# Order of the first index-query rotation and the index-key evacuation on VectorE in layer 1

A Trainium2 kernel in raw Bass, reviewed for correctness before it was run.

## The reference

~~~python
import math
import jax, jax.numpy as jnp
from jax import lax
import numpy as np
D_MODEL = 2048
BATCH = 1
SEQ = 256
DEPTH = 2
N_MIXERS = 2
N_HEADS = 16
HEAD_DIM = D_MODEL // N_HEADS
DSA_KV_HEADS = 4
DSA_GROUP = N_HEADS // DSA_KV_HEADS
IDX_HEADS = 16
IDX_DIM = 128
TOPK_MAX = 256
Q_BLOCK = 128
D_FF = 5632
CONV_WIDTH = 3
ROPE_THETA = 10000.0
NORM_EPS = 1e-6
N_A_LAYERS = (DEPTH + 1) // 2
N_B_LAYERS = DEPTH // 2
DSA_Q_COLS = N_HEADS * HEAD_DIM
DSA_KV_COLS = DSA_KV_HEADS * HEAD_DIM
DSA_QI_COLS = IDX_HEADS * IDX_DIM
DSA_KI_COLS = IDX_DIM
DSA_WI_COLS = IDX_HEADS
DSA_IN_COLS = DSA_Q_COLS + 2 * DSA_KV_COLS + DSA_QI_COLS + DSA_KI_COLS + DSA_WI_COLS
kernel_name = "hybrid_stickbreaking_dsa_convffn"
def _rmsnorm(x, g):
    xf = x.astype(jnp.float32)
    y = xf * lax.rsqrt(jnp.mean(xf * xf, axis=-1, keepdims=True) + NORM_EPS)
    return (y * g.astype(jnp.float32)).astype(x.dtype)
def _rope_tables(seq_len, dim):
    inv_freq = 1.0 / (ROPE_THETA ** (jnp.arange(0, dim, 2, dtype=jnp.float32) / dim))
    ang = jnp.arange(seq_len, dtype=jnp.float32)[:, None] * inv_freq[None, :]
    return jnp.cos(ang), jnp.sin(ang)
def _rope(x, cos, sin):
    half = x.shape[-1] // 2
    shp = (x.shape[1],) + (1,) * (x.ndim - 3) + (half,)
    c = cos.reshape(shp).astype(x.dtype)
    s = sin.reshape(shp).astype(x.dtype)
    x1, x2 = x[..., :half], x[..., half:]
    return jnp.concatenate([x1 * c - x2 * s, x2 * c + x1 * s], axis=-1)
def _stick_breaking_attention(h, w_qkv, w_o):
    B, S, _ = h.shape
    qkv = (h @ w_qkv).reshape(B, S, 3, N_HEADS, HEAD_DIM)
    q = qkv[:, :, 0].transpose(0, 2, 1, 3)
    k = qkv[:, :, 1].transpose(0, 2, 1, 3)
    v = qkv[:, :, 2].transpose(0, 2, 1, 3)
    nb = S // Q_BLOCK
    q_blocks = q.reshape(B, N_HEADS, nb, Q_BLOCK, HEAD_DIM).transpose(2, 0, 1, 3, 4)
    s_pos = jnp.arange(S)
    scale = 1.0 / math.sqrt(HEAD_DIM)
    def one_block(args):
        qb, bi = args
        t_pos = bi * Q_BLOCK + jnp.arange(Q_BLOCK)
        z = jnp.einsum('bhtd,bhsd->bhts', qb, k).astype(jnp.float32) * scale
        mask = (s_pos[None, :] < t_pos[:, None])[None, None]
        neg_log_1m_beta = jnp.where(mask, jax.nn.softplus(z), 0.0)
        between = lax.cumsum(neg_log_1m_beta, axis=3, reverse=True) - neg_log_1m_beta
        log_a = jax.nn.log_sigmoid(z) - between
        a = jnp.where(mask, jnp.exp(log_a), 0.0)
        return jnp.einsum('bhts,bhsd->bhtd', a.astype(v.dtype), v)
    out = lax.map(one_block, (q_blocks, jnp.arange(nb)))
    out = out.transpose(1, 0, 3, 2, 4).reshape(B, S, N_HEADS * HEAD_DIM)
    return out @ w_o
def _dsa_attention(h, w_in, q_norm_g, k_norm_g, ik_norm_g, w_o):
    B, S, _ = h.shape
    proj = h @ w_in
    o0 = DSA_Q_COLS
    o1 = o0 + DSA_KV_COLS
    o2 = o1 + DSA_KV_COLS
    o3 = o2 + DSA_QI_COLS
    o4 = o3 + DSA_KI_COLS
    q = proj[..., :o0].reshape(B, S, N_HEADS, HEAD_DIM)
    k = proj[..., o0:o1].reshape(B, S, DSA_KV_HEADS, HEAD_DIM)
    v = proj[..., o1:o2].reshape(B, S, DSA_KV_HEADS, HEAD_DIM)
    qi = proj[..., o2:o3].reshape(B, S, IDX_HEADS, IDX_DIM)
    ki = proj[..., o3:o4]
    wi = proj[..., o4:]
    cos, sin = _rope_tables(S, HEAD_DIM)
    q = _rope(_rmsnorm(q, q_norm_g), cos, sin)
    k = _rope(_rmsnorm(k, k_norm_g), cos, sin)
    cos_i, sin_i = _rope_tables(S, IDX_DIM)
    qi = _rope(qi, cos_i, sin_i)
    ki = _rope(_rmsnorm(ki, ik_norm_g), cos_i, sin_i)
    topk = min(TOPK_MAX, S // 4)
    nb = S // Q_BLOCK
    q_b = q.reshape(B, nb, Q_BLOCK, N_HEADS, HEAD_DIM).swapaxes(0, 1)
    qi_b = qi.reshape(B, nb, Q_BLOCK, IDX_HEADS, IDX_DIM).swapaxes(0, 1)
    wi_b = wi.reshape(B, nb, Q_BLOCK, IDX_HEADS).swapaxes(0, 1)
    s_pos = jnp.arange(S)
    b_idx = jnp.arange(B)[:, None, None]
    idx_scale = 1.0 / math.sqrt(IDX_DIM)
    head_w_scale = 1.0 / math.sqrt(IDX_HEADS)
    attn_scale = 1.0 / math.sqrt(HEAD_DIM)
    def one_block(args):
        qb, qib, wib, bi = args
        t_pos = bi * Q_BLOCK + jnp.arange(Q_BLOCK)
        logits = jnp.einsum('bthe,bse->bths', qib, ki).astype(jnp.float32) * idx_scale
        score = jnp.einsum('bths,bth->bts', jax.nn.relu(logits),
                           wib.astype(jnp.float32)) * head_w_scale
        admissible = (s_pos[None, :] <= t_pos[:, None])[None]
        score = jnp.where(admissible, score, -jnp.inf)
        _, sel = lax.top_k(score, topk)
        k_sel = k[b_idx, sel]
        v_sel = v[b_idx, sel]
        valid = sel <= t_pos[None, :, None]
        qg = qb.reshape(B, Q_BLOCK, DSA_KV_HEADS, DSA_GROUP, HEAD_DIM)
        s = jnp.einsum('btgrd,btkgd->btgrk', qg, k_sel).astype(jnp.float32) * attn_scale
        s = jnp.where(valid[:, :, None, None, :], s, -jnp.inf)
        p = jax.nn.softmax(s, axis=-1)
        o = jnp.einsum('btgrk,btkgd->btgrd', p.astype(v.dtype), v_sel)
        return o.reshape(B, Q_BLOCK, N_HEADS * HEAD_DIM)
    out = lax.map(one_block, (q_b, qi_b, wi_b, jnp.arange(nb)))
    out = out.swapaxes(0, 1).reshape(B, S, N_HEADS * HEAD_DIM)
    return out @ w_o
def _conv_ffn(h, w_up, conv_w, conv_b, w_down):
    u = h @ w_up
    S = u.shape[1]
    up = jnp.pad(u, ((0, 0), (CONV_WIDTH - 1, 0), (0, 0)))
    c = conv_b
    for j in range(CONV_WIDTH):
        c = c + up[:, j:j + S] * conv_w[j]
    gate, val = jnp.split(c, 2, axis=-1)
    return (jax.nn.silu(gate) * val) @ w_down
def setup_inputs(seed: int = 0) -> dict:
    key = jax.random.key(seed)
    ks = jax.random.split(key, 16)
    f32 = jnp.float32
    def nrm(k, shape, fan_in):
        return jax.random.normal(k, shape, f32) * (fan_in ** -0.5)
    def gain(k, shape):
        return 1.0 + 0.02 * jax.random.normal(k, shape, f32)
    return {
        "x": jax.random.normal(ks[0], (BATCH, SEQ, D_MODEL), f32),
        "attn_norm_g": gain(ks[1], (DEPTH, D_MODEL)),
        "ffn_norm_g": gain(ks[2], (DEPTH, D_MODEL)),
        "sb_w_qkv": nrm(ks[3], (N_A_LAYERS, D_MODEL, 3 * N_HEADS * HEAD_DIM), D_MODEL),
        "sb_w_o": nrm(ks[4], (N_A_LAYERS, N_HEADS * HEAD_DIM, D_MODEL), N_HEADS * HEAD_DIM),
        "dsa_w_in": nrm(ks[5], (N_B_LAYERS, D_MODEL, DSA_IN_COLS), D_MODEL),
        "dsa_q_norm_g": gain(ks[6], (N_B_LAYERS, HEAD_DIM)),
        "dsa_k_norm_g": gain(ks[7], (N_B_LAYERS, HEAD_DIM)),
        "dsa_ik_norm_g": gain(ks[8], (N_B_LAYERS, IDX_DIM)),
        "dsa_w_o": nrm(ks[9], (N_B_LAYERS, N_HEADS * HEAD_DIM, D_MODEL), N_HEADS * HEAD_DIM),
        "ffn_w_up": nrm(ks[10], (DEPTH, D_MODEL, 2 * D_FF), D_MODEL),
        "ffn_conv_w": nrm(ks[11], (DEPTH, CONV_WIDTH, 2 * D_FF), CONV_WIDTH),
        "ffn_conv_b": 0.01 * jax.random.normal(ks[12], (DEPTH, 2 * D_FF), f32),
        "ffn_w_down": nrm(ks[13], (DEPTH, D_FF, D_MODEL), D_FF),
    }
def reference(x, attn_norm_g, ffn_norm_g, sb_w_qkv, sb_w_o, dsa_w_in, dsa_q_norm_g,
              dsa_k_norm_g, dsa_ik_norm_g, dsa_w_o, ffn_w_up, ffn_conv_w, ffn_conv_b,
              ffn_w_down):
    for i in range(DEPTH):
        h = _rmsnorm(x, attn_norm_g[i])
        j = i // N_MIXERS
        if i % N_MIXERS == 0:
            mix = _stick_breaking_attention(h, sb_w_qkv[j], sb_w_o[j])
        else:
            mix = _dsa_attention(h, dsa_w_in[j], dsa_q_norm_g[j], dsa_k_norm_g[j],
                                 dsa_ik_norm_g[j], dsa_w_o[j])
        x = x + mix
        h = _rmsnorm(x, ffn_norm_g[i])
        x = x + _conv_ffn(h, ffn_w_up[i], ffn_conv_w[i], ffn_conv_b[i], ffn_w_down[i])
    return x
_drawn_inputs = setup_inputs
def setup_inputs(seed=0):
    import zlib
    import numpy as np
    out = dict(_drawn_inputs(seed))
    spreads = {}
    factors = {'dsa_q_norm_g': 8.0, 'dsa_k_norm_g': 8.0, 'dsa_ik_norm_g': 3.512, 'ffn_conv_b': 3.808}
    for name, (base, spread) in spreads.items():
        noise = np.random.default_rng([zlib.crc32(name.encode()), seed]).standard_normal(out[name].shape)
        drawn = base * np.exp(spread * noise) if base else spread * noise
        out[name] = __import__('jax').numpy.asarray(drawn.astype(out[name].dtype))
    for name, factor in factors.items():
        out[name] = (out[name] * factor).astype(out[name].dtype)
    return out
~~~

## The kernel before

This version passed the check below.

Parts that the change does not touch are left out, as marked.

~~~python
from contextlib import ExitStack
import numpy as np
import concourse.bass as bass
from concourse import mybir
F32 = mybir.dt.float32
F32R = mybir.dt.float32r
ALU = mybir.AluOpType
ACT = mybir.ActivationFunctionType
AX = mybir.AxisListType
P = 128
D = 2048
T = 256
KT = D // P
FF = 5632
FT = FF // P
NH = 16
PAIRS = NH // 2
KVH = 4
TOPK = min(256, T // 4)
TI = TOPK
TOPK_STEPS = 2 * (2 + 2 * (TOPK // 8) - 1 + 8)
EPS = 1e-6
ATT_SCALE = float(P) ** -0.5
WI_SCALE = float(P) ** -0.5 * float(NH) ** -0.5
BIG = 1e30
PIECE = 1024
HALF = PIECE // 2
RING = 4
QKV0 = PAIRS * 12
DUOS = (PAIRS - 2) // 2
L0_LAST = QKV0 - 12
WO = 4 * 8
UPG = FF // 512
UP = UPG * 16
DN = 4 * (FT // 2)
# ... lines 36 to 42 left out
BASE_WO = (QKV0, L1_Q + 4 * PAIRS)
NPIECES = BASE_WO[1] + WO + UP + DN
GROUPS = 4 + 2 * UPG + 4
V_GAIN = 0
V_CONV = 4 * KT
V_DSA = V_CONV + 2 * UPG * 32
NV = V_DSA + 3
C_TRI, C_ONE, C_AVG, C_ID, C_SBM, C_CM, C_COS, C_SIN = 0, 128, 256, 384, 512, 640, 1024, 1280
NC = 1536
ZN = 2 * (T + P)
Z1 = 2 * T
def build(nc, x_in, w_all, vecs_in, consts_in, out):
    with ExitStack() as ctx:
        def sb(name, shape, dt=F32, to=ctx):
            return to.enter_context(nc.sbuf_tensor(name, shape, dt))
        def sem(name):
            return ctx.enter_context(nc.semaphore(name))
        psum = ctx.enter_context(nc.psum_tensor("psum", [P, 8, 512], F32))
# ... lines 61 to 165 left out
        THREE = ((0, 0), (0, 1), (1, 0))
# ... lines 167 to 587 left out
        def _(dve):
# ... lines 589 to 786 left out
                        softplus_sum(j)
                        softplus_low(j)
                        v_low(DUOS + 1, [(T, psum[:, 4, st * T:(st + 1) * T]) for st in range(2)])
            l0_first()
            with dve.Fori(0, DUOS) as i:
                l0_two(i)
            l0_last()
            def l0_tail(e):
                if e == 1:
                    l0_aw_lo(PAIRS - 1)
                if e == 3:
                    l0_out(PAIRS - 1)
            out_groups(BASE_WO[0], 8, 1, 0, l0_tail)
            def conv_scalars(layer, i, val, k, j):
                return vecs[:, bass.ds(V_CONV + layer * UPG * 32 + times(i, 32) + val * 16 + k * 4 + j, 1)]
            def up_slot(layer, i, e):
                val = int(e >= 15)
                u = 2 * UPG * layer + 2 * i + val
                f = UPG * layer + i
                if e in (7, 15):
                    dve.wait_ge(ub_copied, u + 1)
                    dve.tensor_tensor(part[:, :, :], psum[:, 4 * val:4 * val + 4, 0:T], part[:, :, :], ALU.add).then_inc(acc_free, 1)
                    dve.wait_ge(acc_free, GROUPS * layer + 4 + 2 * i + val + 1)
                    dve.tensor_tensor(upad[:, :, 2:T + 2], part[:, :, :], over_heads(rs[:, 0:T], 4), ALU.mult).then_inc(up_scaled, 1)
                if e in (9, 17):
                    dve.wait_ge(tap0, u + 1)
                    for j, done in ((1, tap1), (2, tap2)):
                        for k in range(4):
                            last = dve.scalar_tensor_tensor(out=conv[:, k, :], in0=upad[:, k, j:j + T], scalar=conv_scalars(layer, i, val, k, j),
                                                            in1=conv[:, k, :], op0=ALU.mult, op1=ALU.add)
                        last.then_inc(done, 1)
                        dve.wait_ge(done, u + 1)
                if e == 18:
                    dve.wait_ge(silu_ready, f + 1)
                    dve.tensor_tensor(gates[:, :, :], gates[:, :, :], conv[:, :, :], ALU.mult).then_inc(gated, 1)
                if e == 20:
                    dve.wait_ge(h_hi, f + 1)
                    dst = hid[:, bass.ds(4 * i, 4), :]
                    dve.tensor_tensor(dst[:, :, T:2 * T], gates[:, :, :], f32(dst[:, :, 0:T]), ALU.subtract).then_inc(h_ready, 1)
            def mlp_layer(layer):
                base = BASE_WO[layer] + WO
                m = 1 + 2 * layer
                if layer == 0:
                    dve.wait_ge(pads_zero, 1)
                    dve.wait_ge(vecs_in_s, 16)
                for e in range(7):
                    if e == 1:
                        norm(m, 3)
                    split(base + e + RING)
                    if e == 4:
                        recip(m)
                        dve.wait_ge(rs_ready, m + 1)
                with dve.Fori(0, UPG) as i:
                    for e in range(7, 23):
                        split(base + e + RING, i, 16)
                        up_slot(layer, i, e)
                out_groups(base + UP, FT // 2, 2 + 2 * layer, 7)
            mlp_layer(0)
            def evac_index(B, bank0):
                n = T - TI
                dve.wait_ge(rb_copied, B + 1)
                dve.tensor_tensor(tu[:, :, TI:T], psum[:, bank0:bank0 + 2, 0:n], tu[:, :, TI:T], ALU.add).then_inc(rb_sum, 1)
            def evac(B, bank0, nh, nb, u=tu):
                dve.wait_ge(rb_copied, B + 1)
                dve.tensor_tensor(u[:, 0:nh, :], psum[:, bank0:bank0 + nh, 0:T], u[:, 0:nh, :], ALU.add).then_inc(rb_sum, 1)
                dve.wait_ge(rb_sum, B + 1)
                dve.tensor_tensor(u[:, 0:nh, :], u[:, 0:nh, :], over_heads(rs[:, 0:T], nh), ALU.mult).then_inc(rb_u, 1)
            def rope_index(B, after):
                n = T - TI
                dve.wait_ge(rb_sum, B + 1)
                dve.tensor_tensor(ra[:, :, TI:T], tu[:, :, TI:T], cos_t[:, TI:T].unsqueeze(1).to_broadcast([P, 2, n]), ALU.mult)
                for lo, hi in ((0, P // 2), (P // 2, 0)):
                    last = dve.tensor_tensor(rb[hi:hi + P // 2, :, TI:T], tu[lo:lo + P // 2, :, TI:T],
                                             sin_t[lo:lo + P // 2, TI:T].unsqueeze(1).to_broadcast([P // 2, 2, n]), ALU.mult)
                last.then_inc(terms, 1)
                dve.wait_ge(terms, B + 1)
                if after is not None:
                    dve.wait_ge(*after)
                dve.tensor_tensor(qr[:, :, TI:T], ra[:, :, TI:T], rb[:, :, TI:T], ALU.add).then_inc(qr_ready, 1)
            def rope(B, nh, nb, c_t, s_t, dst, after=None, parts=("cos", "sin", 1), u=tu):
                if "cos" in parts:
                    dve.wait_ge(rb_u, nb + 1)
                    dve.tensor_tensor(ra[:, 0:nh, :], u[:, 0:nh, :], over_heads(c_t, nh), ALU.mult)
                if "sin" in parts:
                    for lo, hi in ((0, P // 2), (P // 2, 0)):
                        last = dve.tensor_tensor(rb[hi:hi + P // 2, 0:nh, :], u[lo:lo + P // 2, 0:nh, :],
                                                 s_t[lo:lo + P // 2, :].unsqueeze(1).to_broadcast([P // 2, nh, T]), ALU.mult)
                    last.then_inc(terms, 1)
                    dve.wait_ge(terms, B + 1)
                    dve.tensor_tensor(ra[:, 0:nh, :], ra[:, 0:nh, :], rb[:, 0:nh, :], ALU.add).then_inc(roped, 1)
                if 1 in parts:
                    if after is not None:
                        dve.wait_ge(*after)
                    dve.wait_ge(roped, nb + 1)
                    dve.wait_ge(rsn_ready, nb + 1)
                    dve.tensor_tensor(dst, ra[:, 0:nh, :], rsn[:, 0:nh, :], ALU.mult).then_inc(qr_ready, 1)
            def rope_prev(B, kind, nb=None, parts=("cos", "sin", 1)):
                if kind == "ki":
                    rope(B, 1, nb, rope_c[:, 2, :], rope_s[:, 2, :], ki[:, :].unsqueeze(1), u=tki)
                elif kind == "qi":
                    first = isinstance(B, int) and B == 0
                    rope_index(B, None if first else (lg_ready, B - 1))
                elif kind == "k":
                    rope(B, 2, nb, rope_c[:, 1, :], rope_s[:, 1, :], k_all[:, 2 * (B - 9):2 * (B - 9) + 2, :])
                else:
                    after = (lg_ready, 8) if isinstance(B, int) and B == 11 else (s_ready, B - 11)
                    rope(B, 2, nb, rope_c[:, 0, :], rope_s[:, 0, :], qr[:, :, :], after, parts)
            def add_scores(t):
                dve.wait_ge(rl_ready, t + 1)
                for h in range(2):
                    dve.wait_ge(sc_half if h else sc_ready, t + 1)
                    for th in range(2):
                        c = slice(at[th], at[th] + width[th])
                        last = dve.scalar_tensor_tensor(out=score[:, c], in0=rl[:, h, c], scalar=wi_s[:, th, bass.ds(2 * t + h, 1)],
                                                        in1=score[:, c], op0=ALU.mult, op1=ALU.add)
                    last.then_inc(sc_ready if h else sc_half, 1)
            step = [0]
            def both(op):
                for th in (1, 0):
                    if step[0] >= 2:
                        dve.wait_ge(topk_s, step[0] - 1)
                    op(th, slice(at[th], at[th] + width[th])).then_inc(topk_s, 1)
                    step[0] += 1
            def mask_scores():
                dve.wait_ge(sc_ready, PAIRS + 1)
                both(lambda th, c: dve.tensor_tensor(score[:, c], score[:, c], cmask[:, c], ALU.add))
                both(lambda th, c: dve.tensor_copy(work[:, c], score[:, c]))
            def top_rounds(lo, hi):
                for r in range(lo, hi):
                    both(lambda th, c: dve.max(top8[:, th, :], work[:, c]))
                    if r < TOPK // 8 - 1:
                        both(lambda th, c: dve.match_replace(work[:, c], top8[:, th, :], work[:, c], -3e38))
            def select(part):
                thr = top8[:, :, 7:8]
                if part == 0:
                    both(lambda th, c: dve.tensor_scalar(work[:, c], score[:, c], thr[:, th, :], None, ALU.is_gt))
                    both(lambda th, c: dve.tensor_reduce(tk_n[:, th, 0:1], work[:, c], AX.X, ALU.add))
                    both(lambda th, c: dve.tensor_scalar(tk_n[:, th, 1:2], tk_n[:, th, 0:1], -1.0, float(TOPK), ALU.mult, ALU.add))
                    both(lambda th, c: dve.tensor_scalar(score[:, c], score[:, c], thr[:, th, :], None, ALU.is_equal))
                else:
                    both(lambda th, c: dve.tensor_tensor_scan(cum[:, c], ones[:, 0:width[th]], score[:, c], 0.0, ALU.mult, ALU.add))
                    both(lambda th, c: dve.scalar_tensor_tensor(out=score[:, c], in0=cum[:, c], scalar=tk_n[:, th, 1:2], in1=score[:, c],
                                                                op0=ALU.is_le, op1=ALU.mult))
                    both(lambda th, c: dve.tensor_tensor(work[:, c], work[:, c], score[:, c], ALU.add))
                    both(lambda th, c: dve.scalar_tensor_tensor(out=selm[:, c], in0=work[:, c], scalar=BIG, in1=cmask2[:, c],
                                                                op0=ALU.mult, op1=ALU.add))
            def maxes(t):
                dve.wait_ge(s_ready, t + 1)
                for th in range(2):
                    last = dve.tensor_reduce(mx[:, th, :], psum[:, 6:8, at[th]:at[th] + width[th]], AX.X, ALU.max)
                last.then_inc(mx_ready, 1)
                dve.wait_ge(mx_ready, t + 1)
                dve.tensor_scalar(nmx[:, :, :], mx[:, :, :], -ATT_SCALE, None, ALU.mult).then_inc(nm_ready, 1)
            def normalise(t):
                dve.wait_ge(p_ready, t + 1)
                dve.reciprocal(rc[:, :, :], sums[:, :, :]).then_inc(rc_ready, 1)
                dve.wait_ge(rc_ready, t + 1)
                for h in range(2):
                    for th in range(2):
                        c = slice(at[th], at[th] + width[th])
                        last = dve.tensor_scalar(pr[:, h, c], pr[:, h, c], rc[:, th, h:h + 1], None, ALU.mult)
                last.then_inc(pn_ready, 1)
            def out_lo(t):
                dve.wait_ge(att_hi, PAIRS + t + 1)
                dst = att[:, bass.ds(2 * t, 2), :]
                dve.tensor_tensor(dst[:, :, T:2 * T], psum[:, 4, :].rearrange("p (h t) -> p h t", h=2), f32(dst[:, :, 0:T]),
                                  ALU.subtract).then_inc(att_ready, 1)
            def index_weights():
                dve.wait_ge(wi_turned, 1)
                dve.wait_ge(rcs_s, 1)
                for th in range(2):
                    last = dve.tensor_scalar(wi_s[:, th, :], psum[:, 4, th * P:th * P + NH], rs[:, T + th:T + th + 1], rcs[:, th:th + 1],
                                             ALU.mult, ALU.mult)
                last.then_inc(wis_ready, 1)
                dve.wait_ge(wis_ready, 1)
            for e in range(4):
                if e == 0:
                    norm_low(2, 3)
                split(L1_QI0 + e + RING)
                if e == 0:
                    norm_sum(2, 3)
                if e == 2:
                    dve.wait_ge(cst_in, 32)
                    for n in range(3):
                        dve.tensor_scalar(rope_c[:, n, :], cos_t, vecs[:, V_DSA + n:V_DSA + n + 1], None, ALU.mult)
                        last = dve.tensor_scalar(rope_s[:, n, :], sin_t, vecs[:, V_DSA + n:V_DSA + n + 1], None, ALU.mult)
                    last.then_inc(tables_ready, 1)
                    dve.tensor_scalar(cmask2[:, :], cmask, -BIG, None, ALU.add).then_inc(tables_ready, 1)
                    dve.memset(score[:, :], 0.0).then_inc(sc_ready, 1)
                    dve.memset(qr[:, :, 0:TI], 0.0).then_inc(early_zero, 1)
                    dve.memset(ones[:, :], 1.0).then_inc(ones_set, 1)
                    dve.wait_ge(ones_set, 1)
                    dve.wait_ge(tables_ready, 2)
            evac_index(0, 0)
            for e in range(4):
                split(L1_KI + e + RING)
                if e == 0:
                    recip(2)
                    dve.wait_ge(rs_ready, 3)
                    dve.tensor_scalar(rcs[:, :], rs[:, T:T + 2], WI_SCALE, None, ALU.mult).then_inc(rcs_s, 1)
                    rope_prev(0, "qi")
                if e == 1:
                    evac(1, 2, 1, 0, tki)
            dve.wait_ge(wi_copied, 1)
            dve.tensor_tensor(wi_t[:, :], psum[:, 3, 0:T], wi_t[:, :], ALU.add).then_inc(wi_sum, 1)
            def block1(B, i, per, par, nb, prev, t_score, t_soft, t_av, base, extra=None):
                for e in range(4):
                    if e == 0 and t_soft is not None:
                        maxes(t_soft)
                        normalise(t_soft)
                    if e == 0 and prev is not None and prev[0] == "qi":
                        rope_prev(B - 1, *prev)
                    split(base + e + RING, i, per)
                    if e == 1 and t_score is not None:
                        add_scores(t_score)
                    if e == 1 and prev is not None and prev[0] != "qi":
                        rope_prev(B - 1, *prev)
                    if e == 3 and nb is None:
                        evac_index(B, 2 * par)
                    elif e == 3:
                        evac(B, 2 * par, 2, nb)
                    if e == 3:
                        if t_av is not None:
                            out_lo(t_av)
                    if extra is not None:
                        extra(e)
            block1(2, None, 0, 0, None, ("ki", 0), None, None, None, L1_QI, lambda e: index_weights() if e == 3 else None)
            with dve.Fori(0, 3) as i:
                block1(3 + 2 * i, i, 8, 1, None, ("qi",), 2 * i, None, None, L1_QI + 4)
                block1(4 + 2 * i, i, 8, 0, None, ("qi",), 2 * i + 1, None, None, L1_QI + 8)
            for e in range(8):
                split(L1_V + e + RING)
                if e % 4 == 0:
                    add_scores(6 + e // 4)
                if e == 1:
                    rope_prev(8, "qi")
                if e == 4:
                    mask_scores()
                if e >= 5:
                    top_rounds(2 * (e - 5), 2 * (e - 4))
            def topk_a(e):
                if e == 0:
                    top_rounds(6, 8)
            def topk_b(e):
                if e == 0:
                    select(0)
            def topk_c(e):
                if e == 3:
                    select(1)
            block1(9, None, 0, 0, 1, None, None, None, None, L1_K, topk_a)
            block1(10, None, 0, 1, 2, ("k", 1), None, None, None, L1_K + 4, topk_b)
            block1(11, None, 0, 0, 3, ("k", 2), None, None, None, L1_Q, topk_c)
            block1(12, None, 0, 1, 4, ("q", 3), None, None, None, L1_Q + 4)
            with dve.Fori(0, 3) as i:
                block1(13 + 2 * i, i, 8, 0, 5 + 2 * i, ("q", 4 + 2 * i), None, 2 * i, 2 * i, L1_Q + 8)
                block1(14 + 2 * i, i, 8, 1, 6 + 2 * i, ("q", 5 + 2 * i), None, 2 * i + 1, 2 * i + 1, L1_Q + 12)
            def l1_head(e):
                if e in (0, 3):
                    maxes(6 + e // 3)
                    if e == 0:
                        rope_prev(18, "q", 10, ("cos",))
                    normalise(6 + e // 3)
                if e == 1:
                    rope_prev(18, "q", 10, (1,))
            def l1_tail(e):
                if e == 0:
                    rope_prev(18, "q", 10, ("sin",))
                if e == 2:
                    out_lo(6)
                if e == 5:
                    out_lo(7)
            out_groups(BASE_WO[1], 8, 3, 0, l1_tail, l1_head)
            mlp_layer(1)
            add_last()
        @block.tensor
        def _(pe):
            def mm(o, lhsT, rhs, start=False):
                return pe.matmul(o, lhsT, rhs, start=start, stop=True, skip_group_check=True)
            def proj(c, i, per, bank0, act_in, kts, k0_, cols, first, by_tile=False, by_col=False, upper_free=None):
                if by_tile:
                    pe.wait_ge(lo_half, 1)
                else:
                    pe.wait_ge(lo_ready, times(i, per) + c + 1)
                s = c % RING
                for ct in range(cols // P):
                    if ct == 2 and upper_free is not None:
                        pe.wait_ge(*upper_free)
                    for kk in range(kts):
                        w = slice(kk * cols + ct * P, kk * cols + (ct + 1) * P)
                        k = k0_ + kk
                        if by_tile and ct == 0 and kk == 2:
                            pe.wait_ge(lo_ready, c + 1)
                        if by_tile and ct == 0:
                            pe.wait_ge(xg_tile, kk + 1)
                        mm(psum[:, bank0 + ct, :], w_hi[:, s, w], act_in[:, k, :], first and kk == 0)
                        last = mm(psum[:, bank0 + ct, 0:T], w_lo[:, s, w], act_in[:, k, 0:T])
                    if by_col:
                        last.then_inc(col_done, 1)
                if not by_col:
                    last.then_inc(piece_used, 1)
            def proj_index(c, i, per, bank0, k0_, first, by_pair=False):
                pe.wait_ge(lo_ready, times(i, per) + c + 1)
                s = c % RING
                n = T - TI
                for ct in range(2):
                    out2 = psum[:, bank0 + ct, 0:2 * n].rearrange("p (a t) -> p a t", a=2)
                    for kk in range(4):
                        if by_pair and ct == 0 and kk == 0:
                            pe.wait_ge(xg_pair, 1)
                        if by_pair and ct == 0 and kk == 2:
                            pe.wait_ge(xg_ready, 11)
                        w = slice(kk * 256 + ct * P, kk * 256 + (ct + 1) * P)
                        both = xg[:, k0_ + kk, :].rearrange("p (a t) -> p a t", a=2)[:, :, TI:T]
                        mm(out2, w_hi[:, s, w], both, first and kk == 0)
                        last = mm(psum[:, bank0 + ct, 0:n], w_lo[:, s, w], xg[:, k0_ + kk, TI:T])
                last.then_inc(piece_used, 1)
            def proj_tokens(c, i, per, places, kts, k0_, cols, first):
                pe.wait_ge(lo_ready, times(i, per) + c + 1)
                s = c % RING
                for kk in range(kts):
                    w = slice(kk * cols, (kk + 1) * cols)
                    for th in range(2):
                        k = k0_ + kk
                        new = first and kk == 0 and places[th][1]
                        x_hi, x_lo = xg[:, k, th * P:(th + 1) * P], xg[:, k, T + th * P:T + (th + 1) * P]
                        mm(places[th][0], x_hi, w_hi[:, s, w], new)
                        mm(places[th][0], x_hi, w_lo[:, s, w])
                        last = mm(places[th][0], x_lo, w_hi[:, s, w])
                last.then_inc(piece_used, 1)
            def stat(m, bank):
                pe.wait_ge(fold_ready, 2 * (m + 1))
                if m == 0:
                    pe.wait_ge(avg_in, 16)
                mm(psum[:, bank, 0:T], avg_d[:, :], gates[:, 0, :], True)
                for th in range(2):
                    last = mm(psum[:, bank, T + th:T + th + 1], gates[:, 0, th * P:(th + 1) * P], avg_d[:, 0:1])
                last.then_inc(stat_ready, 1)
            def settle(bank):
                for n in range(3):
                    mm(psum[:, bank, 0:T], xg[:, 0, 0:P], xg[:, 1, 0:T], True)
                    mm(psum[:, bank, 0:P], xg[:, 0, 0:P], xg[:, 1, 0:P], True)
            def out_groups(base, layer, per, src, n0, ready, tail=None):
                for g in range(4):
                    n = GROUPS * layer + n0 + g
                    if g >= 2 or n0:
                        pe.wait_ge(acc_free, n - 1)
                    for e in range(per):
                        upper = ready(e) if g == 0 else None
                        final = layer and n0 and g == 3 and e == per - 1
                        proj(base + g * per + e, None, 0, 4 * (g % 2), src, 2, 2 * e, 512, e == 0, by_col=final, upper_free=upper)
                        if tail and g == 0:
                            tail(e)
            def l0_logits(j):
                pe.wait_ge(q_ready, j + 1)
                pe.wait_ge(k_ready, j + 1)
                pe.wait_ge(z_seeded, j + 1)
                for h in range(2):
                    for kp, qp in THREE:
                        mm(psum[:, 5, h * T:(h + 1) * T], k_hl[:, h, kp, 0:P], q_hl[:, h, qp, :])
                        last = mm(psum[:, 6, h * P:(h + 1) * P], k_hl[:, h, kp, P:T], q_hl[:, h, qp, P:T])
                last.then_inc(z_ready, 1)
            def l0_tri(j):
                pe.wait_ge(sp_ready, j + 1)
                late = psum[:, 5, :].rearrange("p (h t) -> p h t", h=2)[:, :, P:T]
                for part_ in range(2):
                    mm(psum[:, 5, :], tri_r[:, :], sp_hl[:, part_, 0:Z1])
                    mm(late, neg_r[:, :], sp_hl[:, part_, Z1:ZN].rearrange("p (h t) -> p h t", h=2))
                    last = mm(psum[:, 6, 0:T], tri_r[:, :], sp_hl[:, part_, Z1:ZN])
                last.then_inc(la_ready, 1)
            def l0_av(j, n_v, off):
                pe.wait_ge(a_ready, j + 1)
                pe.wait_ge(v_ready, n_v)
                if not (isinstance(j, int) and j == 0):
                    pe.wait_ge(att_ready, j)
                for h in range(2):
                    for n, (vp, ap) in enumerate(THREE):
                        mm(psum[:, 7, h * T:(h + 1) * T], v_hl[:, 0, vp, off + h * P:off + (h + 1) * P], aw_hl[:, ap, h * T:(h + 1) * T], h == 0 and n == 0)
                        last = mm(psum[:, 7, h * T + P:(h + 1) * T], v_hl[:, 1, vp, off + h * P:off + (h + 1) * P],
                                  aw_hl[:, ap, Z1 + h * P:Z1 + (h + 1) * P])
                last.then_inc(o_ready, 1)
            def v_single(c, q):
                proj_tokens(c, None, 0, ((psum[:, 4, 0:T], True), (psum[:, 4, T:2 * T], False)), 4, 4 * q, 256, q == 0)
            def l0_before(e, p, n_v):
                if e == 2:
                    l0_logits(p)
                if e == 5:
                    l0_tri(p)
                if e == 7:
                    l0_av(p, n_v, T)
            def l0_first():
                for e in range(12):
                    if e in (2, 4, 6):
                        pe.wait_ge(xg_ready, e // 2)
                    if e < 8:
                        q = e // 2
                        proj(e, None, 0, e % 2 * 2, xg, 4, 4 * q, 256, q == 0, by_tile=e == 0)
                    else:
                        v_single(e, e - 8)
                    if e == 8:
                        stat(0, 7)
            def l0_two(i):
                c0, a = 12, 2 * i + 1
                for e in range(24):
                    if e == 0:
# ... lines 1191 to 1404 left out
def kernel(x, attn_norm_g, ffn_norm_g, sb_w_qkv, sb_w_o, dsa_w_in, dsa_q_norm_g, dsa_k_norm_g, dsa_ik_norm_g, dsa_w_o,
# ... lines 1406 to 1419 left out
    kv = KVH * P
    q, k, v, qi, kk, wi = np.split(win, np.cumsum([D, kv, kv, D, P]), axis=1)
    def mlp(layer):
        up = a["up"][layer]
        both = np.concatenate([_pieces(up[:, :FF], 2, 512), _pieces(up[:, FF:], 2, 512)], axis=1)
        return flat(both, _pieces(a["dn"][layer], 2, 512))
    qip = _pieces(qi, 4, 256)
    w_all = np.concatenate(
        flat(*l0, _pieces(a["wo0"][0], 2, 512)) + mlp(0)
# ... lines 1429 to 1445 left out
    aps = {n: nc.dram_tensor(n, v.shape, F32, kind="ExternalInput").ap() for n, v in ins.items()}
    out = nc.dram_tensor("out_t", (P, KT, T), F32, kind="ExternalOutput").ap()
# ... lines 1448 to 1452 left out
~~~

## The change

In the sparse-attention layer, VectorE evacuates the first index-query pair (block 0) into `tu`, then the index key (block 1) into `tki`, and applies rope to both. The change moves block 0's rope from the first slot of the index-key pieces to the second, behind the key's evacuation. The weight split for the next ring slot and the key's sum and scale then no longer queue behind four rope instructions. Block 0's result is needed only once the rotated key exists, so it has time to spare.

~~~diff
--- before.py
+++ after.py
@@ -983,11 +983,11 @@
                 if e == 0:
                     recip(2)
                     dve.wait_ge(rs_ready, 3)
                     dve.tensor_scalar(rcs[:, :], rs[:, T:T + 2], WI_SCALE, None, ALU.mult).then_inc(rcs_s, 1)
-                    rope_prev(0, "qi")
                 if e == 1:
                     evac(1, 2, 1, 0, tki)
+                    rope_prev(0, "qi")
             dve.wait_ge(wi_copied, 1)
             dve.tensor_tensor(wi_t[:, :], psum[:, 3, 0:T], wi_t[:, :], ALU.add).then_inc(wi_sum, 1)
             def block1(B, i, per, par, nb, prev, t_score, t_soft, t_av, base, extra=None):
                 for e in range(4):
~~~

## The check

The check is the build for the chip, then a run in the instruction-level simulator with its race detector on. The run must end, and the outputs must be finite and agree with the reference within bounds. The ways it can end:

A. it passes
B. a data race: two accesses to the same memory (SBUF, PSUM or DRAM) that nothing orders, a PSUM bank conflict among them
C. a semaphore race: a wait that different increments can meet, or an increment or clear that is not ordered with a wait and can change what the wait sees
D. deadlock or hang: instructions wait on each other for ever, whether the build finds the cycle, the simulator stops, or the run times out
E. NaN or inf turns up in an output or on the way
F. wrong values: finite, but they differ from the reference by more than the check allows
G. a read of memory that was never written or still holds another tile's data, or an access out of bounds
H. the build refuses the kernel: no space, an operand or instruction that the hardware rules do not allow, or a check of the builder such as low-precision accumulation
I. the chip stops the program with an error

## The review, before the run

**Least trust: a possible wait cycle with ScalarE.** DVE now runs `evac(1, 2, 1, 0, tki)`, whose first line is `dve.wait_ge(rb_copied, B + 1)`, that is `rb_copied >= 2`, before block 0's rope raises `terms` to 1. The copier of block 1 is outside the shown code. If it uses a uniform guard such as `terms >= B` before every copy, it waits for `terms >= 1` while DVE waits for it, and the kernel hangs. In the old order that guard would have been met.

Against this, block 1 goes to its own tensor `tki`, while block 0's rope reads `tu`. The copy needs no permission from that rope, and a separate `tki` makes sense mainly if the copy is free of it. The guard can be needed only from block 2 on.

**TensorE side of a hang.** The index logits need the rotated key, which `rope_prev(1, "ki")` writes in `block1(2, ...)` at `e == 1`. TensorE therefore has no use for block 0's `qr` during the key pieces. The pieces needed for `rb_copied = 2` were split at least RING = 4 slots earlier. No cycle there.

**Counts.**
- `rb_sum`: block 0 gives 1 through `evac_index(0, 0)`, block 1 gives 2. The moved `wait_ge(rb_sum, 1)` sees 2 already, and both increments come from DVE in order. Safe.
- `terms`: block 0 gives 1, the key gives 2. The order is unchanged, and the waits are `B + 1`.
- `qr_ready`: block 0 gives 1, the key gives 2. The order is unchanged, so consumers counting it see the same producer for each value.
- `rb_u`: the key's scaling gives 1, and `rope` for the key waits for `nb + 1 = 1`. Safe.

**`tu` reused by block 2.** The copy for block 2 follows TensorE's last piece, L1_QI+3. That piece needs the split at key slot `e == 3`, which DVE issues after the moved rope. The rope's reads of `tu` are therefore ordered before that copy even without an explicit guard.

**`ra` and `rb` reused by the key's rope.** Previously `rb_u` was raised after block 0's rope, so the key's `wait_ge(rb_u, 1)` also covered the final add that reads `ra` and `rb`. Now `rb_u` is raised first and that cover is gone. The split of L1_QI+5, just before the key's rope, reaches back through TensorE's use of L1_QI+1 to the split at key slot 1. That split now precedes the moved rope, so it does not cover it either.

What remains is a write after a read on one in-order engine: the earlier add starts first and the later multiply writes later. The Trainium skill's VectorE page warns of same-engine read-after-write, and those pairs still carry waits (`terms`, `rb_sum`). `wi_sum` is also raised after the moved rope, and TensorE's turn of `wi_t` may order it further. A strict detector would be needed to object.

**`qr`.** `after` is None for block 0, as before. The memset covers columns 0:TI and the rope writes TI:T, so they are disjoint.

**PSUM.** The moved code reads only SBUF. `evac(1)` reads bank 2 while the `wi` pieces use bank 3, as before.

**Initialised reads.** `cos_t` and `sin_t` are guarded by `dve.wait_ge(cst_in, 32)` in the previous loop. `tu[:, :, TI:T]` was written by `evac_index(0, 0)`. Block 1 does not touch `tu`.

**Operands and numerics.** The same instructions run on the same operands, and each half of the sine product has both inputs at the same start partition. Results are bit-identical if ordering holds.

**Later slots.** Key slots 2 and 3, `wi_sum` and `block1(2)` are unchanged and merely follow a slightly later rope. No loop trip count changes, since the moved call is outside every `Fori`.

Chances: A 74%, B 7%, C 2%, D 14%, E 0.5%, F 1.5%, G 0.5%, H 0.3%, I 0.2%.

Forecast: A.

## The result

The version failed with a data race.

~~~text
RaceCondition: Single-core race (core 0)
WRITE(ra) without proper synchronization with prior op READ(ra) which is DVE instruction #836, but this WRITE is only synchronized with DVE instructions through #835.
Prior Instruction I-3247 : DVE TensorTensor wait:S[terms]>=1 out=[dt.float32@qr_set+64:[[512, 128], [256, 2], [1, 192]]] in=[dt.float32@ra_set+64:[[512, 128], [256, 2], [1, 192]], dt.float32@rb_set+64:[[512, 128], [256, 2], [1, 192]]] op=AluOpType.add  update:S[qr_ready]++1
Current Instruction I-3259 : DVE TensorTensor wait:S[rb_u]>=1 out=[dt.float32@ra_set:[[512, 128], [1, 256]]] in=[dt.float32@tki_set:[[256, 128], [1, 256]], dt.float32@rope_c_set+512:[[768, 128], [1, 256]]] op=AluOpType.mult 
~~~

## The repair

A later version passed the same check. Against the failing version:

~~~diff
--- before.py
+++ after.py
@@ -876,18 +876,19 @@
                     dve.tensor_tensor(ra[:, 0:nh, :], ra[:, 0:nh, :], rb[:, 0:nh, :], ALU.add).then_inc(roped, 1)
                 if 1 in parts:
                     if after is not None:
                         dve.wait_ge(*after)
                     dve.wait_ge(roped, nb + 1)
                     dve.wait_ge(rsn_ready, nb + 1)
                     dve.tensor_tensor(dst, ra[:, 0:nh, :], rsn[:, 0:nh, :], ALU.mult).then_inc(qr_ready, 1)
             def rope_prev(B, kind, nb=None, parts=("cos", "sin", 1)):
                 if kind == "ki":
+                    dve.wait_ge(qr_ready, 1)
                     rope(B, 1, nb, rope_c[:, 2, :], rope_s[:, 2, :], ki[:, :].unsqueeze(1), u=tki)
                 elif kind == "qi":
                     first = isinstance(B, int) and B == 0
                     rope_index(B, None if first else (lg_ready, B - 1))
                 elif kind == "k":
                     rope(B, 2, nb, rope_c[:, 1, :], rope_s[:, 1, :], k_all[:, 2 * (B - 9):2 * (B - 9) + 2, :])
                 else:
                     after = (lg_ready, 8) if isinstance(B, int) and B == 11 else (s_ready, B - 11)
                     rope(B, 2, nb, rope_c[:, 0, :], rope_s[:, 0, :], qr[:, :, :], after, parts)
~~~

## Why

**The fault.** The moved call `rope_prev(0, "qi")` now comes after `evac(1, 2, 1, 0, tki)`. This takes away the cover that the key's wait on `rb_u` gave: it had ordered block 0's last read of `ra` before the key's first write to `ra`.

The prior instruction in the message is the last line of `rope_index`: `dve.tensor_tensor(qr[:, :, TI:T], ra[:, :, TI:T], rb[:, :, TI:T], ALU.add).then_inc(qr_ready, 1)`. Its offset of 64 and its run of 192 elements over two heads fit `TI = 64` and `T = 256`. It waits on `terms >= 1`, which is `B + 1` for block 0.

The current instruction is the "cos" line of `rope` for the key: `dve.tensor_tensor(ra[:, 0:nh, :], u[:, 0:nh, :], over_heads(c_t, nh), ALU.mult)`, with `u=tki`. Its only wait is `dve.wait_ge(rb_u, nb + 1)`, so `rb_u >= 1`. It writes columns 0 to 255 of the first head, which overlaps the earlier read in columns 64 to 255.

**Why the earlier version passed.** There, block 0's rope ran at `e == 0`, and `evac(1, ...)` raised `rb_u` at `e == 1`. That increment came after the add in VectorE order, so waiting for `rb_u >= 1` covered the add as well. The code never named the pair `ra` read and `ra` write; the fence came from position.

**The arithmetic of the message.** In the failing order `evac` ends with the scaling that raises `rb_u`. Then come the cosine product, two sine products and the add. If the add is VectorE instruction #836, the second sine product is #835 and the scaling is #832, counted in code order.

VectorE has waited for `terms >= 1`, which the second sine product raises. That accounts for "only synchronized with DVE instructions through #835". Nothing between there and the key's rope in the shown code waits for `qr_ready`, the semaphore #836 raises.

`wi_sum` is raised after the add, but raising a semaphore orders nothing by itself. The shown VectorE wait on `wi_turned` is in `index_weights()`, called at `e == 3` of `block1(2, ...)`. The key's rope runs at `e == 1`.

**The second tensor.** The same add reads `rb`, and the key's sine products write `rb` with no wait between them and the cosine product. That pair was equally uncovered. The tool stopped at `ra`, so no report on `rb` was seen.

**The repair.** The one new line, `dve.wait_ge(qr_ready, 1)` in the `"ki"` branch of `rope_prev`, removes the fault. In the shown code the first increment of `qr_ready` is block 0's add, so the value 1 means that add has finished. The wait stands before the cosine and the sine products, and so covers both `ra` and `rb`.

The constant 1 fits, because the shown code uses the `"ki"` kind once, in `block1(2, ...)`. This is a true ordering edge, not a silencing of the check. The moved call stays where the change put it, and the later version passed.

Putting the call back at `e == 0` also works, since that is the version before. The `k` and `q` branches of `rope_prev` have nothing to do with the fault.

**Not settled.** The body of `split` is left out. The message shows that no wait in it covered #836. The numbers #832 to #835 are matched by counting code lines, not by a listing.

## On a chip

Probably only the checker objects: the pair is a write after a read on one engine whose queue is strict FIFO by the Trainium skill's page "TensorE: Matmul & The Clock Gate", and the code places at least the `wi_t` add between the two. The skill's page "VectorE: DVE Perf Modes" measures stale data only for a same-engine read after a write. No page or run shown measures a write after a read between two VectorE instructions, so harm is not shown and is not excluded.

## The review in hindsight

The review found the cause and chose another letter. It wrote "Now `rb_u` is raised first and that cover is gone", named `ra` and `rb`, and named the final add as the reader.

The step that went wrong is "What remains is a write after a read on one in-order engine", followed by "A strict detector would be needed to object." It assumed that the race detector accepts program order on one engine for this kind of pair. The check runs with the detector on, and nothing shown grants that exemption. The measured stale reads on the chip were taken as the limit of what the check would report.

A second loose end was "TensorE's turn of `wi_t` may order it further". The shown code closes the direct route: the wait on `wi_turned` is in `index_weights()` at `e == 3`, and the key's rope is at `e == 1`. A route through TensorE's later pieces lies in code that is left out, and the message shows that none covered the add.

The least trust went to a hang over `rb_copied`, with 14% against 7% for the race. The argument that `tki` frees the copy from block 0's rope was sound: the repaired version keeps that order and passed.

## What to carry to other kernels

When a block of work moves past an instruction that raises a semaphore, list every later wait on that semaphore and ask which earlier reads and writes it covered only by position. Check shared scratch tensors such as `ra` and `rb` for writes after reads on the same engine too, because in this run the detector did not accept program order for such a pair. If the cover is lost, look for a semaphore that the last reader already raises, and check that the value waited for cannot be reached without that reader's increment.
